# A change to a kernel

A Trainium2 kernel in raw Bass. Each change is traced through the code before it is run; then its result is given, and at the end why.

## The inputs

From the reference program:

~~~python
D_MODEL = 1024
BATCH = 1
SEQ = 1024
DEPTH = 2
GRID_W = 64
N_META = 16
EPS = 1e-6
ATTN_HEADS = 8
ATTN_KV_HEADS = 2
HEAD_DIM = 128
KV_REP = ATTN_HEADS // ATTN_KV_HEADS
ROPE_AXIS_DIM = HEAD_DIM // 2
ROPE_THETA = 10000.0
Q_BLOCK = 128
ATTN_WIDTH = ATTN_HEADS * HEAD_DIM
KV_WIDTH = ATTN_KV_HEADS * HEAD_DIM
S5_WIDTH = D_MODEL
S5_GROUP = 16
S5_GROUPS = S5_WIDTH // S5_GROUP
S5_STATE = 64
EVEN_IN_WIDTH = 2 * ATTN_WIDTH + 2 * KV_WIDTH + 2 * S5_WIDTH
EVEN_SPLITS = (ATTN_WIDTH, ATTN_WIDTH + KV_WIDTH, ATTN_WIDTH + 2 * KV_WIDTH,
               2 * ATTN_WIDTH + 2 * KV_WIDTH, 2 * ATTN_WIDTH + 2 * KV_WIDTH + S5_WIDTH)
MLSTM_WIDTH = 2 * D_MODEL
MLSTM_HEADS = 8
MLSTM_HEAD_V = MLSTM_WIDTH // MLSTM_HEADS
MLSTM_HEAD_QK = MLSTM_HEAD_V // 2
CONV_W = 5
CHUNK = 64
PAD_FRONT = CHUNK - N_META
NEG_BIG = -1e9
N_EVEN = (DEPTH + 1) // 2
N_ODD = DEPTH // 2
kernel_name = 'hybrid_attn_s5_mlstm_encoder'
~~~

The reference program's inputs, by name, type and shape:

~~~text
x: float32 [1, 1024, 1024]
meta_tokens: float32 [16, 1024]
norm_pre: float32 [2, 1024]
norm_post: float32 [2, 1024]
w_in_even: float32 [1, 1024, 4608]
q_norm: float32 [1, 128]
k_norm: float32 [1, 128]
ssm_a_re: float32 [1, 2, 64, 64]
ssm_a_im: float32 [1, 2, 64, 64]
ssm_log_dt: float32 [1, 2, 64]
ssm_b_re: float32 [1, 2, 64, 64, 16]
ssm_b_im: float32 [1, 2, 64, 64, 16]
ssm_c_re: float32 [1, 2, 64, 16, 64]
ssm_c_im: float32 [1, 2, 64, 16, 64]
ssm_d: float32 [1, 1024]
w_glu: float32 [1, 1024, 1024]
b_glu: float32 [1, 1024]
w_out_even: float32 [1, 2048, 1024]
w_in_odd: float32 [1, 1024, 4096]
conv_w: float32 [1, 5, 2048]
conv_b: float32 [1, 2048]
w_q: float32 [1, 8, 256, 128]
w_k: float32 [1, 8, 256, 128]
w_v: float32 [1, 8, 256, 256]
w_igate: float32 [1, 2, 2048, 8]
b_igate: float32 [1, 2, 8]
w_fgate: float32 [1, 2, 2048, 8]
b_fgate: float32 [1, 2, 8]
w_ogate: float32 [1, 2048, 2048]
b_ogate: float32 [1, 2048]
head_norm: float32 [1, 2048]
mlstm_skip: float32 [1, 2048]
w_out_odd: float32 [1, 2048, 1024]
~~~

## The kernel

This version passes the check below. Parts that the changes do not touch are left out, as marked.

~~~python
from contextlib import ExitStack, contextmanager
import math
import numpy as np
import concourse.bass as bass
from concourse import mybir
D = 1024
L = 1040
META = 16
P = 128
KC = D // P
HEADS, KV, HD = 8, 2, 128
G, GP, NS = 64, 16, 64
T = P // GP
CH = L // T
GB = 8
W2 = 2048
MH, MV, MK = 8, 256, 128
# ... lines 18 to 41 left out
class Signal:
    def __init__(self, sem, per=1, credit=0):
        self.sem, self.per, self.credit = sem, per, credit
    def start(self, eng):
        eng.sem_inc(self.sem, self.credit)
    def wait(self, eng, i, k):
        eng.wait_ge(self.sem, i * self.per + (k + self.credit))
class Steps:
    def __init__(self, eng, sem):
        self.eng, self.sem, self.n, self.base = eng, sem, 0, 0
# ... lines 52 to 61 left out
    def loop(self, count, per):
        before = self.n
        with self.eng.Fori(0, count) as i:
            self.n, self.base = 0, i * per + before
            yield i
            assert self.n == per, (self.n, per)
        self.n, self.base = before + count * per, 0
def trunk(nc, a, out):
    outer = ExitStack()
    Stage.finished = []
    with outer:
# ... lines 73 to 76 left out
        d = dict(
# ... lines 78 to 82 left out
            tab=dram("tab", G // GB, P, 2, 2, GB // 2 * T * GP),
            tab_in=dram("tab_in", EARLY, P, 2, 2, GB // 2 * T * GP),
# ... lines 85 to 136 left out
class Stage:
# ... lines 138 to 141 left out
    def sb(self, name, shape, dtype=F32):
        Stage.count += 1
        return self.stack.enter_context(self.nc.sbuf_tensor(f"{name}_{Stage.count}", shape, dtype))
# ... lines 145 to 147 left out
    def sem(self, name):
        Stage.count += 1
        self.sems.append(self.nc.alloc_semaphore(f"{name}_{Stage.count}"))
        return self.sems[-1]
    def flag(self, name, per=1, credit=0):
        return Signal(self.sem(name), per, credit)
# ... lines 154 to 167 left out
def constants(nc, top, a, c):
    NA = sum(n for _, n in COLS_A)
    c["ident"] = top.sb("ident", [P, P])
# ... lines 171 to 174 left out
    with stage(nc) as s:
        ra, rb = s.sb("ra", [P, P]), s.sb("rb", [P, P])
        pt = s.ps("pt", 512)
        loaded, turned = s.sem("params_loaded"), s.sem("turned")
        with nc.Block() as block:
            @block.sync
            def _(sp):
                sp.dma_start(c["ident"][:, :], a["ident"]).then_inc(loaded, 16)
# ... lines 183 to 189 left out
            def _(dve):
                nc.vector.memset(c["ones"][:, :], 1.0)
                nc.vector.memset(c["eps"][:, :], EPS)
                dve.wait_ge(turned, 1)
                half = c["head_norm"]
                nc.vector.tensor_copy(c["cols_a"][:, 0:half], pt[:, 0:half])
                nc.vector.tensor_scalar(c["cols_a"][:, half:NA], pt[:, half:NA], 0.5, None, ALU.mult)
                nc.vector.tensor_copy(c["conv_w"][:, :], pt[:, 128:128 + CONV * 16])
            @block.tensor
            def _(pe):
                pe.wait_ge(loaded, 16 * (len(COLS_A) + 2))
                nc.tensor.transpose(pt[:, 0:NA], ra[0:NA, :], c["ident"][0:NA, 0:NA])
                nc.tensor.transpose(pt[:, 128:128 + CONV * 16], rb[0:CONV * 16, :],
                                    c["ident"][0:CONV * 16, 0:CONV * 16]).then_inc(turned, 1)
    a_cols = c["cols_a"]
    c["col"] = lambda name, i: a_cols[:, c[name] + i:c[name] + i + 1]
class Weights:
    def __init__(self, nc, s, units, raw, loaded, tiles=None):
# ... lines 208 to 212 left out
        self.split = s.flag("w_split", per=2 * units, credit=4)
        self.used = s.flag("w_used", per=units, credit=2)
        self.steps = s.sem("split_steps")
    def load(self, sp, i, u, source):
        self.split.wait(sp, i, 2 * (u - 1))
        half = self.tiles[u] // 2
        for part in range(2):
            tiles = slice(part * half, (part + 1) * half)
            sp.dma_start(self.raw[:, u % 2, tiles, :], source[:, tiles, :]).then_inc(self.loaded[u % 2][part], 16)
    def split_all(self, gp, turns, ones):
        self.split.start(gp)
        do = Steps(gp, self.steps)
        with do.loop(turns, 2 * self.units) as i:
            for u in range(self.units):
                b, half = u % 2, self.tiles[u] // 2
                for part in range(2):
                    gp.wait_ge(self.loaded[b][part], i * (8 * self.units) + 16 * (u // 2 + 1))
                    if part == 0:
                        self.used.wait(gp, i, u - 1)
                    tiles = slice(part * half, (part + 1) * half)
                    hi, lo, raw = self.hi[:, b, tiles], self.lo[:, b, tiles], self.raw[:, b, tiles]
                    one = ones[:, 0:1].unsqueeze(2).broadcast_to([P, half, P])
                    do(self.nc.gpsimd.tensor_tensor(hi, raw, one, ALU.mult))
                    self.nc.gpsimd.tensor_tensor(lo, raw, hi.bitcast(F32), ALU.subtract).then_inc(self.split.sem, 1)
    def product(self, pe, i, u, region, x, first=True, last=True, between=None):
        b, kc = u % 2, self.tiles[u]
        for k in range(kc):
            if k % (kc // 2) == 0:
                self.split.wait(pe, i, 2 * u + 1 + k // (kc // 2))
            hi, lo = x(k)
            for w, z in ((self.hi, lo), (self.hi, hi), (self.lo, hi)):
                for off, n in PIECES:
                    ins = self.nc.tensor.matmul(region[:, PO + off:PO + off + n], w[:, b, k, :], z[:, off:off + n],
                                                start=(first and k == 0 and w is self.hi and z is lo),
                                                stop=(last and k == kc - 1 and w is self.lo))
            if between is not None and k < kc - 1:
                between(k)
        ins.then_inc(self.used.sem, 1)
        return ins
def pair(x):
    return lambda k: (x[0][:, k, :], x[1][:, k, :])
ROWS = []
# ... lines 255 to 261 stand in the diff
        sp.dma_start(dst[0:META - off, :], a["meta_tokens"][off:META, :]).then_inc(sem, 16)
        sp.dma_start(dst[META - off:m, :], a["x"][0:off + m - META, :]).then_inc(sem, 16)
        return 32
    sp.dma_start(dst[0:m, :], a["x"][off - META:off - META + m, :]).then_inc(sem, 16)
    return 16
def project_rows(nc, a, d, c, w_out, cat, layer, tiles, given, out=None, h=None):
    HK, SL, HQ = KC, 3, 2
    NQ = HK // HQ
    NTL = len(tiles)
    groups = [tiles[g:g + SL] for g in range(0, NTL, SL)]
    NG = len(groups)
    W = max(sum(m for _, m in g) for g in groups)
    more = h is not None
    NORMS = 2 if more else 1
    with stage(nc) as s:
        x = h if more else [s.sb(n, [P, HK, L], F32R) for n in ("x_hi", "x_lo")]
        w = [s.sb(n, [P, HK, D], F32R) for n in ("w_hi", "w_lo")]
        wr = given["w"]
        xr = given["x"] + [s.sb("x_raw", [P, HQ, W]) for q in range(len(given["x"]), NQ)]
        part, early = s.sb("part", [P, 2, D]), s.sb("early", [P, 2, D])
        resid, y = s.sb("resid", [P, 2, D]), s.sb("y", [P, 2, D])
        sq = s.sb("sq", [P, D])
# ... lines 284 to 287 left out
        wl = given["w_loaded"]
# ... lines 289 to 291 left out
        summed = s.sem("tile_summed")
# ... lines 293 to 298 left out
        scaled, turned = s.sem("rows_scaled"), s.sem("rows_turned")
# ... lines 300 to 307 left out
        with nc.Block() as block:
            @block.sync
            def _(sp):
# ... lines 311 to 317 left out
                def load_w(at):
                    if at >= 2:
                        sp.wait_ge(wl_done, 2 * (at - 1))
                    sp.dma_start(wr[:, at % 2, :], wv[at]).then_inc(wl[at % 2], 16)
# ... lines 322 to 334 left out
                for j in range(NORMS):
                    name, at = (("norm_post", layer), ("norm_pre", layer + 1))[j]
                    sp.dma_start(gain[:, j, :], a[name][at * D:(at + 1) * D].unsqueeze(0).broadcast_to([P, D])
# ... lines 338 to 372 left out
            def _(gp):
                for at in range(2 * HK):
                    gp.wait_ge(wh_done, at + 1)
                    for n in range(2):
                        cols = slice(n * 512, n * 512 + 512)
                        nc.gpsimd.tensor_tensor(w[1][:, at % HK, cols], wr[:, at % 2, cols],
                                                w[0][:, at % HK, cols].bitcast(F32), ALU.subtract).then_inc(wl_done, 1)
            @block.tensor
            def _(pe):
# ... lines 382 to 395 left out
                def turn_rows(t):
# ... lines 397 to 400 left out
                    for k in range(KC):
                        at = (k // 4) * 512 + (k % 4) * m
                        ins = nc.tensor.transpose(turn[:, at:at + m], y[0:m, t % 2, k * P:(k + 1) * P],
                                                  c["ident"][0:m, 0:m])
                        if k % 4 == 3:
                            ins.then_inc(turned, 1)
# ... lines 407 to 417 left out
                for hf in range(2):
                    for k in range(1 - hf, HK):
                        pe.wait_ge(xl_done, hf * NG * HK + k + 1)
                        pe.wait_ge(wl_done, 2 * (hf * HK + k + 1))
                        for t in range(SL):
# ... lines 423 to 425 left out
                            if k == HK - 1:
                                ins.then_inc(summed, 1)
                    for t in range(SL, NTL):
# ... lines 429 to 434 left out
                        ins.then_inc(summed, 1)
# ... lines 436 to 439 left out
            def _(act):
                def w_hi(hf, k):
                    at = hf * HK + k
                    act.wait_ge(wl[at % 2], 16 * (at // 2 + 1))
                    if hf:
                        if k < HK - 1:
                            act.wait_ge(w_used, k + 1)
                        else:
                            act.wait_ge(summed, NTL)
                    nc.scalar.activation(w[0][:, k, :], wr[:, at % 2, :], ACT.Copy).then_inc(wh_done, 1)
                def x_hi(hf, g, ks=range(HK)):
                    off, n = group_cols(g)
                    for k in ks:
                        if k % HQ == 0:
                            act.wait_ge(xl[k // HQ], 16 * (hf * NG + g + 1))
                            if hf and k == 0:
                                act.wait_ge(summed, min((g + 1) * SL, NTL))
                        nc.scalar.activation(x[0][:, k, off:off + n], xr[k // HQ][:, k % HQ, 0:n], ACT.Copy).then_inc(xh_done, 1)
                def part_copy(t):
                    m = tiles[t][1]
                    act.wait_ge(summed, t + 1)
                    if t >= 2:
                        act.wait_ge(part_stored[t % 2], 16 * (t // 2))
                    for n in range(2):
                        cols = slice(n * 512, n * 512 + 512)
                        nc.scalar.activation(part[0:m, t % 2, cols], slot[t % SL][0:m, cols],
                                             ACT.Copy).then_inc(part_copied, 1)
# ... lines 467 to 475 left out
                def split_h(t):
                    off, m = tiles[t]
                    for n in range(2):
                        act.wait_ge(turned, 2 * t + n + 1)
                        nc.scalar.activation(h[0][:, 4 * n:4 * n + 4, off:off + m],
                                             turn[:, 512 * n:512 * n + 4 * m].rearrange("p (k t) -> p k t", k=4),
                                             ACT.Copy).then_inc(hi_done, 1)
# ... lines 483 to 513 left out
            def _(dve):
                v = nc.vector
                do = Steps(dve, steps)
                for hf in range(2):
                    for g in range(NG):
                        off, n = group_cols(g)
                        for k in range(HK):
                            dve.wait_ge(xh_done, (hf * NG + g) * HK + k + 1)
                            v.tensor_tensor(x[1][:, k, off:off + n], xr[k // HQ][:, k % HQ, 0:n],
                                            x[0][:, k, off:off + n].bitcast(F32), ALU.subtract).then_inc(xl_done, 1)
# ... lines 524 to 528 left out
                def make(t):
                    off, m = tiles[t]
                    b = t % 2
                    dve.wait_ge(summed, NTL + t + 1)
                    dve.wait_ge(tile_loaded[b], loads_until(t))
                    if more and t >= 2:
                        dve.wait_ge(turned, 2 * t - 2)
                    for n in range(2):
                        cols = slice(n * 512, n * 512 + 512)
                        v.tensor_tensor(y[0:m, b, cols], slot[(NTL + t) % SL][0:m, cols], early[0:m, b, cols],
                                        ALU.add).then_inc(added, 1)
# ... lines 540 to 542 left out
                    v.tensor_tensor(resid[0:m, b, :], y[0:m, b, :], resid[0:m, b, :], ALU.add).then_inc(made, 1)
# ... lines 544 to 547 left out
                def lower(t):
                    off, m = tiles[t]
                    for n in range(2):
                        dve.wait_ge(hi_done, 2 * t + n + 1)
                        v.tensor_tensor(h[1][:, 4 * n:4 * n + 4, off:off + m],
                                        turn[:, 512 * n:512 * n + 4 * m].rearrange("p (k t) -> p k t", k=4),
                                        h[0][:, 4 * n:4 * n + 4, off:off + m].bitcast(F32),
                                        ALU.subtract).then_inc(lo_done, 1)
# ... lines 556 to 560 left out
def s5_tensors(s, room):
    t = {}
    t["B"] = room[:, 0:2 * G * GP].rearrange("p (q g n) -> p q g n", q=2, g=G)
    at = 2 * G * GP
    for name in ("pw_in", "pw_out"):
# ... lines 566 to 577 left out
def load_given(eng, a, given):
    loaded = given["loaded"]
    for r in range(2):
        rows = slice(r * NS, (r + 1) * NS)
        for q, part in enumerate(("re", "im")):
            eng.dma_start(given["a"][:, q, rows], a["ssm_a_" + part][r]).then_inc(loaded, 16)
        eng.dma_start(given["log_dt"][rows, :],
                      a["ssm_log_dt"][r:r + 1, :].broadcast_to([NS, G])).then_inc(loaded, 16)
    for j in range(T):
        eng.dma_start(given["d"][:, j, :], a["ssm_d"].rearrange("(g p) -> g p", p=GP)).then_inc(loaded, 16)
def load_matrices(eng, a, given):
    for r in range(2):
        rows = slice(r * NS, (r + 1) * NS)
        for q, part in enumerate(("re", "im")):
            eng.dma_start(given["b"][rows, q, :, :],
                          a["ssm_b_" + part][r].rearrange("g n p -> n g p")).then_inc(given["b_loaded"], 16)
            eng.dma_start(given["c"][:, q, :, rows],
                          a["ssm_c_" + part][r].rearrange("(k g) q n -> (g q) k n", k=KC)).then_inc(given["c_loaded"], 16)
def complex_table(eng, do, out, tmp, pw, x, sign, groups=GB):
    v, tt = eng, eng.tensor_tensor
    def p(q):
        return pw[:, q].rearrange("p s g -> p g s").unsqueeze(3).broadcast_to([P, groups, T, GP])
    def y(q):
        return x[:, q].unsqueeze(2).broadcast_to([P, groups, T, GP])
    do.free(tt(tmp[:, 0], p(0), y(0), ALU.mult))
    do(tt(tmp[:, 1], p(1), y(1), ALU.mult))
    do(tt(out[:, 0], tmp[:, 0], tmp[:, 1], ALU.subtract))
    do.free(tt(tmp[:, 0], p(0), y(1 if sign > 0 else 2), ALU.mult))
    do(tt(tmp[:, 1], p(1), y(0), ALU.mult))
    return tt(out[:, 1], tmp[:, 0], tmp[:, 1], ALU.add if sign > 0 else ALU.subtract)
# ... lines 608 to 623 stand in the diff
        uv = d["u"].rearrange("s p g c -> (s p) g c")
        with nc.Block() as block:
            @block.sync
# ... lines 627 to 638 stand in the diff
                    sp.dma_start(us[:, g, :], uv[:, g, :]).then_inc(loaded[n % 2], 16)
# ... lines 640 to 655 stand in the diff
                summed.start(pe)
# ... lines 657 to 674 stand in the diff
                        for q in range(2):
                            cols = slice(q * CH, (q + 1) * CH)
                            nc.tensor.matmul(zp[g % 4][f, cols], wl[:, g, q, f], us[:, nb * GB + g, :],
                                             start=True, stop=True)
                            last = nc.tensor.matmul(zp[g % 4][r, cols], wl[:, g, q, r], us[:, nb * GB + g, ::-1],
                                                    start=True, stop=True)
# ... lines 681 to 696 stand in the diff
                            nc.scalar.activation(
                                t["Z"][:, 1:CH + 1, :, gg].rearrange("p c q g -> p q (c g)"),
                                zp[g % 4][:, 0:2 * CH].rearrange("p (q c) -> p q c", q=2),
                                ACT.Copy).then_inc(stored.sem, 1)
def s5_scan(nc, gp, t, tmp, steps, turns):
    do = Steps(gp, steps)
    tt = nc.gpsimd.tensor_tensor
    with do.loop(CH // 2, 6) as i:
        for b in range(2):
            now = t["Z"][:, bass.ds(i * 2 + b, 1), :, :]
            nxt = t["Z"][:, bass.ds(i * 2 + (b + 1), 1), :, :].rearrange("p k q g -> p (k q) g")
            gp.sem_inc(turns, 1)
            do(tt(tmp[:, :, :, :], now.broadcast_to([P, 2, 2, G]),
                  t["step"][:, :, :].rearrange("p (o q) g -> p o q g", o=2), ALU.mult))
            do(tt(nxt, nxt, tmp[:, :, 0, :], ALU.add))
            gp.sem_inc(turns, 1)
            do(tt(nxt, nxt, tmp[:, :, 1, :], ALU.add))
TABLE_STEPS = 4 + 2 * 6
def s5_outputs(nc, a, c, d, t, vt, given):
    BACK = (T - 1) * GP
    K = 2 * BACK + GP
    HALF = GB // 2
    NB = G // GB
    with stage(nc) as s:
# ... lines 721 to 723 left out
        table = s.sb("tab", [P, 4, 2, GB, T, GP])
# ... lines 725 to 732 left out
        tab_loaded, set_apart = [s.sem(f"table_loaded{b}") for b in range(4)], s.sem("b_set_apart")
# ... lines 734 to 742 left out
        with nc.Block() as block:
            @block.sync
            def _(sp):
# ... lines 746 to 757 left out
                def load_table(n):
                    if n >= 4:
                        sp.wait_ge(done, (n - 3) * GB)
                    sp.dma_start(table[:, n % 4].rearrange("p q g s f -> p (q g s f)"),
                                 d["tab"][n].rearrange("p q h x -> p (q h x)")).then_inc(tab_loaded[n % 4], 16)
# ... lines 763 to 783 left out
                for b in range(2):
                    for part in range(2):
                        k = slice(part * KC // 2, (part + 1) * KC // 2)
# ... lines 787 to 793 left out
            def _(dve):
                v = nc.vector
                do = Steps(dve, steps)
                f, r = slice(0, NS), slice(NS, P)
                def set_b_apart(n):
                    g = slice(n * GB, (n + 1) * GB)
                    if n >= 2:
                        dve.wait_ge(lag, 2 * (n - 1))
                    v.tensor_copy(apart[f, n % 2, :, :, 0:GP], t["B"][f, :, g, :])
                    v.tensor_copy(apart[r, n % 2, :, :, 32:32 + GP], t["B"][r, :, g, :]).then_inc(set_apart, 1)
# ... lines 804 to 806 left out
                do(v.tensor_tensor(diag[:, :, :], t["skip"][0:GP, :].unsqueeze(2).broadcast_to([GP, G, GP]),
                                   c["ident"][0:GP, 0:GP].unsqueeze(1).broadcast_to([GP, G, GP]), ALU.mult))
                def lags(n):
                    for m in range(2):
# ... lines 811 to 816 left out
                        v.tensor_tensor(dst[:, :, BACK:BACK + GP],
                                        zero[m][0:GP, 0:HALF * GP].rearrange("p (g k) -> p g k", g=HALF),
                                        diag[:, n * GB + m * HALF:n * GB + (m + 1) * HALF, :], ALU.add)
# ... lines 820 to 835 left out
            def _(pe):
                flat = "p t q -> p (t q)"
                def lags(n):
                    for m in range(GB):
                        h, at = m // HALF, m % HALF
                        if m == 0:
                            pe.wait_ge(set_apart, n + 1)
                            pe.wait_ge(tab_loaded[n % 4], 16 * (n // 4 + 1))
# ... lines 844 to 846 left out
                        for q in range(2):
                            nc.tensor.matmul(zero[h][0:GP, at * GP:(at + 1) * GP], t["B"][:, q, n * GB + m, :],
                                             t["C"][:, 2 * q, n * GB + m, :], start=(q == 0), stop=(q == 1))
                        for q in range(2):
                            last = nc.tensor.matmul(ends[h][0:32 + GP, at * P:(at + 1) * P], apart[:, n % 2, q, m, :],
                                                    table[:, n % 4, q, m].rearrange(flat),
# ... lines 853 to 855 left out
                def mix(n):
                    b = n % 2
                    pe.wait_ge(u_loaded[b], 16 * (n // 2 + 1))
                    for half in range(2):
                        pe.wait_ge(gathered[half], n + 1)
                    pe.wait_ge(windowed[b], 16 * T * (n // 2 + 1))
                    for m in range(GB):
# ... lines 863 to 867 left out
                        for q in range(2):
                            last = nc.tensor.matmul(o, table[:, n % 4, q, m].rearrange(flat), rhs[:, b, m, q, :],
# ... lines 870 to 878 left out
            def _(gp):
                rows = slice(NS, P)
# ... lines 881 to 911 left out
class UnitWeights:
# ... lines 913 to 919 left out
    def load(self, sp, u, source):
        half = self.tiles[u] // 2
        for part in range(2):
            if u >= 2:
                sp.wait_ge(self.split, 2 * (u - 2) + (part + 1 if self.tiles[u] == self.tiles[u - 2] else 2))
            tiles = slice(part * half, (part + 1) * half)
            sp.dma_start(self.raw[:, u % 2, tiles, :], source[:, tiles, :]).then_inc(self.loaded[u % 2][part], 16)
    def split_half(self, gp, u, part, ones):
        half = self.tiles[u] // 2
# ... lines 929 to 936 left out
        self.nc.gpsimd.tensor_tensor(lo, raw, hi.bitcast(F32), ALU.subtract).then_inc(self.split, 1)
# ... lines 938 to 957 left out
def front(nc, a, c, d, h, t, kr, vt):
# ... lines 959 to 972 left out
    HG = GB // 2
# ... lines 974 to 980 left out
    with stage(nc) as s:
# ... lines 982 to 991 left out
        more = s.sb("table", [P, 2 * HG * T * GP])
# ... lines 993 to 1014 left out
        scaled, turned = s.sem("rows_scaled"), s.sem("rows_turned")
# ... lines 1016 to 1037 left out
        with nc.Block() as block:
            @block.sync
            def _(sp):
# ... lines 1041 to 1056 left out
                sp.dma_start(gain, a["norm_pre"][0:D].unsqueeze(0).broadcast_to([P, D])).then_inc(gain_loaded, 16)
# ... lines 1058 to 1064 left out
                def store_tables(u):
                    for n in made_after[u]:
                        sp.wait_ge(tabled, n + 1)
                        kind, m = jobs[n]
                        sp.dma_start(d["tab" if kind == "out" else "tab_in"][m // 2, :, :, m % 2, :], tabs[n % 2].rearrange("p (q x) -> p q x", q=2)).then_inc(tab_stored[n % 2], 16)
# ... lines 1070 to 1092 left out
            def _(pe):
                def turn(n):
                    m = ROWS[n][1]
                    pe.wait_ge(scaled, n + 1)
                    for k in range(KC):
# ... lines 1098 to 1102 left out
                        if k % 4 == 3:
                            ins.then_inc(turned, 1)
# ... lines 1105 to 1153 left out
                for n, one in enumerate(rest):
                    if n == 6:
# ... lines 1156 to 1158 left out
                            nc.tensor.transpose(bank[0][:, q * G:(q + 1) * G], a_in[:, q, :], c["ident"][0:G, 0:G])
                        nc.tensor.transpose(bank[0][:, 2 * G:3 * G], d_rows[:, :, :].rearrange("g s p -> g (s p)"),
                                            c["ident"][0:G, 0:G]).then_inc(a_turned, 1)
# ... lines 1162 to 1173 left out
            def _(act):
                def split_h(n):
                    off, m = ROWS[n]
                    for b in range(2):
                        act.wait_ge(turned, 2 * n + b + 1)
                        nc.scalar.activation(h[0][:, 4 * b:4 * b + 4, off:off + m],
                                             bank[b][:, 0:4 * m].rearrange("p (k t) -> p k t", k=4),
                                             ACT.Copy).then_inc(hi_done, 1)
                def piece(u, p):
# ... lines 1183 to 1187 left out
                    if kind == "u":
                        if p == 0 and u >= 2:
                            act.wait_ge(u_stored[b], 16 * GB * (u // 2))
                        nc.scalar.activation(st[:, b, :, off // T:(off + m) // T].rearrange("p s c -> p c s"),
                                             src.rearrange("p (c s) -> p c s", s=T), ACT.Copy).then_inc(read, 1)
# ... lines 1193 to 1196 left out
                    elif kind in "kq":
# ... lines 1198 to 1208 left out
                        act.sem_inc(read, 1)
                    elif kind == "v":
# ... lines 1211 to 1214 left out
                        nc.scalar.activation(vf[:, off:off + m], src, ACT.Copy).then_inc(v_copied, 1)
                        act.wait_ge(v_copied, NP * n + p + 1)
                        act.sem_inc(read, 1)
# ... lines 1218 to 1229 left out
                def values_out(n, part):
# ... lines 1231 to 1233 left out
                    nc.scalar.activation(vt[0:m, t0:t1, n, 0:HD],
                                         bank[b][0:m, 0:(t1 - t0) * P].rearrange("p (t f) -> p t f", f=P),
                                         ACT.Copy).then_inc(v_out, 1)
                def finish(u):
                    if u in norm_at:
# ... lines 1239 to 1241 left out
                        if kind == "k":
                            nc.scalar.activation(kr[0][:, n, :], resn, ACT.Copy).then_inc(k_hi, 1)
# ... lines 1244 to 1289 left out
            def _(dve):
                v = nc.vector
                do = Steps(dve, steps)
                def lower(n):
                    off, m = ROWS[n]
                    for b in range(2):
                        dve.wait_ge(hi_done, 2 * n + b + 1)
                        v.tensor_tensor(h[1][:, 4 * b:4 * b + 4, off:off + m],
                                        bank[b][:, 0:4 * m].rearrange("p (k t) -> p k t", k=4),
                                        h[0][:, 4 * b:4 * b + 4, off:off + m].bitcast(F32),
                                        ALU.subtract).then_inc(lo_done, 1)
                dve.wait_ge(gain_loaded, 16)
                for n in range(NTL + 1):
                    if n < NTL:
# ... lines 1304 to 1306 left out
                        if n >= 2:
                            dve.wait_ge(turned, 2 * n - 2)
# ... lines 1309 to 1315 left out
                def tt(o, i0, i1, op):
                    do(v.tensor_tensor(o, i0, i1, op))
# ... lines 1318 to 1328 left out
                dve.sem_inc(asked, 1)
# ... lines 1330 to 1345 left out
                dve.sem_inc(asked, 1)
# ... lines 1347 to 1384 left out
                    do.free(v.tensor_copy(t["pw_in"][f, e, :, :], pw[f, T - 1 - e, :, :]))
                    do.free(v.tensor_copy(t["pw_in"][r, e, :, :], pw[r, e, :, :]))
# ... lines 1387 to 1407 left out
                dve.sem_inc(tables_done, 1)
# ... lines 1409 to 1415 left out
                def normalise(u):
# ... lines 1417 to 1431 left out
                    dve.sem_inc(normed, 1)
                def gate(u):
                    g = gate_at[u]
                    for p, (off, m) in enumerate(PIECES):
# ... lines 1436 to 1438 left out
                        dve.sem_inc(gated, 1)
                def build(n):
# ... lines 1441 to 1446 left out
                    half = slice(m * HG, (m + 1) * HG)
                    power, x, sign = ("pw_out", "C", -1) if kind == "out" else ("pw_in", "B", 1)
# ... lines 1449 to 1451 left out
                    dve.sem_inc(tabled, 1)
# ... lines 1453 to 1461 left out
def heads(nc, c, d, kr, vt, t):
# ... lines 1463 to 1473 left out
        at = (n + 2) * NT + (NT * (i + 1) - 1) // PARTS[n % 2][2]
# ... lines 1475 to 1484 left out
    with stage(nc) as s:
# ... lines 1486 to 1488 left out
        sb = s.sb("prob", [P, NB, NT, WIDE])
# ... lines 1490 to 1497 left out
        tt, found, sp_done = s.sem("maximum_turned"), s.sem("maximum_found"), s.sem("maximum_spread")
# ... lines 1499 to 1508 left out
        with nc.Block() as block:
# ... lines 1510 to 1540 left out
            def _(pe):
# ... lines 1542 to 1600 left out
                def turn_rows(w, n):
# ... lines 1602 to 1607 left out
                    nc.tensor.transpose(region(n - 1, NT)[:, 0:m], o_row[0:m, w % 3, :],
                                        c["ident"][0:m, 0:m]).then_inc(tu, 1)
# ... lines 1610 to 1623 left out
            def _(act):
                def leading(n):
# ... lines 1626 to 1629 left out
                    nc.scalar.activation(q[0][:, cols], qf[:, cols], ACT.Copy).then_inc(hid, 1)
                def keep(n, j):
# ... lines 1632 to 1635 left out
                    nc.scalar.activation(sb[0:kn, n % NB, j, 0:width],
                                         region(n, j)[0:kn, START[n % 2]:START[n % 2] + width],
                                         ACT.Copy).then_inc(kept, 1)
                def power(n, j):
# ... lines 1640 to 1643 left out
                def take_rows(w):
                    m = PARTS[spot[w][0] % 2][3]
                    act.wait_ge(pv, w + 1)
                    nc.scalar.activation(o_raw[0:m, w % 2, :], o_slot(w)[0:m, :], ACT.Copy).then_inc(taken, 1)
# ... lines 1648 to 1669 left out
            def _(dve):
                v = nc.vector
                do = Steps(dve, steps)
                def rest(n):
                    cols = columns(n, 1)
                    dve.wait_ge(hid, n + 1)
                    v.tensor_tensor(q[1][:, cols], qf[:, cols], q[0][:, cols].bitcast(F32),
                                    ALU.subtract).then_inc(q_done, 1)
# ... lines 1678 to 1700 left out
                def lower(n, j):
# ... lines 1702 to 1707 left out
                    v.tensor_tensor(x, x, region(n, NT + 1)[0:kn, at:at + width], ALU.subtract).then_inc(low, 1)
# ... lines 1709 to 1739 left out
def s5_glu(nc, a, c, d, given):
    with stage(nc) as s:
# ... lines 1742 to 1757 left out
        with nc.Block() as block:
            @block.sync
            def _(sp):
# ... lines 1761 to 1763 left out
                for i in range(KC // 2):
                    for b in range(2):
                        if i:
                            weights.load(sp, i, b, glu[:, :, i * 256 + b * P:i * 256 + (b + 1) * P])
                        gated.wait(sp, i, b - 1)
                        sp.dma_start(gate[:, b, :], d["gb"][i * 2 + b]).then_inc(gl[b], 16)
                weights.split.wait(sp, KC // 2, 0)
# ... lines 1771 to 1781 left out
            def _(pe):
# ... lines 1783 to 1786 left out
                with pe.Fori(0, KC // 2) as i:
                    for b in range(2):
                        sig.wait(pe, i, b - 1)
                        weights.product(pe, i, b, reg[b], rows)
            @block.scalar
            def _(act):
# ... lines 1793 to 1795 left out
                for j in range(KC):
                    act.wait_ge(yl[j], 16)
                    nc.scalar.activation(yr[0][:, j, :], yin[j], ACT.Copy).then_inc(hid, 1)
                with act.Fori(0, KC // 2) as i:
                    for b in range(2):
                        weights.used.wait(act, i, b + 1)
                        gated.wait(act, i, b - 1)
# ... lines 1803 to 1805 left out
                    for b in range(2):
                        gated.wait(act, i, b + 1)
                        act.dma_start(d["cat"][i * 2 + (KC + b)], out[:, b, :]).then_inc(stored[b].sem, 16)
                for b in range(2):
                    stored[b].wait(act, KC // 2, 0)
            @block.vector
            def _(dve):
                gated.start(dve)
                do = Steps(dve, steps)
                for j in range(KC):
                    dve.wait_ge(hid, j + 1)
                    nc.vector.tensor_tensor(yr[1][:, j, :], yin[j], yr[0][:, j, :].bitcast(F32),
                                            ALU.subtract).then_inc(lod, 1)
                for i in range(KC // 2):
                    for b in range(2):
                        dve.wait_ge(gl[b], i * 16 + 16)
                        stored[b].wait(dve, i, 0)
# ... lines 1823 to 1825 left out
                        sig.wait(dve, i, b + 1)
# ... lines 1827 to 1841 left out
def conv_gates(nc, a, c, d, h, weights, listed, count, raw, sz0):
    EDGE = CONV // 2
    N = NT - 1
    F, B = slice(0, MH), slice(32, 40)
    units = listed[0:count]
    at = {unit: u for u, unit in enumerate(units)}
    with stage(nc) as s:
# ... lines 1849 to 1877 left out
        with nc.Block() as block:
# ... lines 1879 to 1958 left out
            def _(act):
                act.wait_ge(cleared, 1)
                for n, name in enumerate(("igate", "fgate")):
                    for r in range(2):
# ... lines 1963 to 1965 left out
                        act.dma_start(bias[rows:rows + MH, :],
                                      a["b_" + name][r].unsqueeze(1)).then_inc(gates_loaded, 16)
                def value_copy(i, t):
# ... lines 1969 to 1972 left out
                    nc.scalar.activation(vs[0:m, t, :], vp[t % 2][0:m, 0:MV], ACT.Copy).then_inc(v_copied, 1)
# ... lines 1974 to 1976 left out
                def piece(u, j):
# ... lines 1978 to 1981 left out
                    if kind == "x":
# ... lines 1983 to 1986 left out
                        nc.scalar.activation(dst, src, ACT.Copy).then_inc(piece_read, 1)
                    elif kind == "z":
                        nc.scalar.activation(xm[:, 0, b, off:off + n], src, ACT.Sigmoid)
                        nc.scalar.activation(sz0[:, b, off:off + n], src, ACT.Copy).then_inc(piece_read, 1)
# ... lines 1991 to 2007 left out
                def high(i, b):
# ... lines 2009 to 2011 left out
                    nc.scalar.activation(xh[0][:, b, :], xc[:, i % 2, b, :], ACT.Copy).then_inc(xh_hi, 1)
                for u, (kind, i, b) in enumerate(units):
                    p = MH if kind == "z" else i
                    first, second = kind in "xz" and b == 0, kind in "xz" and b == 1
# ... lines 2016 to 2053 left out
            def _(dve):
# ... lines 2055 to 2086 left out
                def low(i, b):
                    dve.wait_ge(xh_hi, 2 * i + b + 1)
                    v.tensor_tensor(xh[1][:, b, :], xc[:, i % 2, b, :], xh[0][:, b, :].bitcast(F32),
                                    ALU.subtract).then_inc(xh_lo, 1)
# ... lines 2091 to 2139 left out
def mlstm_z(nc, a, c, d, h, weights, units, first, hs, raw, sz0):
    LS, WS, FLOOR = 0, 1, 2
    R = 40
    F, B = slice(0, MH), slice(32, 40)
# ... lines 2144 to 2150 left out
    with stage(nc) as s:
# ... lines 2152 to 2180 left out
        kvl = [s.sem(f"kv{b}_loaded") for b in range(2)]
# ... lines 2182 to 2187 left out
        root_done, scaled, turned = s.sem("root_done"), s.sem("h_scaled"), s.sem("h_turned")
# ... lines 2189 to 2219 left out
        with nc.Block() as block:
            @block.sync
            def _(sp):
# ... lines 2223 to 2238 left out
                def load_rows_of(j):
                    sp.dma_start(qk[:, :, :], d["qk"][j].rearrange("n p t -> p n t")).then_inc(qkl, 16)
                    sp.dma_start(bmb[:, :, :], d["bm"][:, j:j + 1, :].rearrange("r h t -> h r t")
                                 .broadcast_to([P, 2, L])).then_inc(bml, 16)
# ... lines 2243 to 2271 left out
                for r in range(2):
                    sp.dma_start(endb[:, r, :, :, :].rearrange("p h e t -> p (h e t)"),
                                 d["ends"][r].rearrange("h e t -> (h e t)").unsqueeze(0)
                                 .broadcast_to([P, MH * 2 * NT])).then_inc(endl, 16)
# ... lines 2276 to 2302 left out
            def _(pe):
# ... lines 2304 to 2353 left out
                def turn(j, n):
# ... lines 2355 to 2362 left out
                            last = nc.tensor.transpose(dst, hs[0:m, t, f * P:(f + 1) * P], c["ident"][0:m, 0:m])
                    last.then_inc(turned, 1)
# ... lines 2365 to 2392 left out
            def _(act):
                do = Steps(act, asteps)
                def high(k):
# ... lines 2396 to 2398 left out
                    nc.scalar.activation(h[0][:, k, :], sz[1][:, k % 2, :], ACT.Copy).then_inc(x_hi, 1)
                def keep_half(u, p):
# ... lines 2401 to 2405 left out
                    nc.scalar.activation(sz0[:, b, off:off + n], zb[(NP * u + p) % 2][:, 0:n],
                                         ACT.Copy).then_inc(o_read, 1)
# ... lines 2408 to 2508 left out
            def _(gp):
                def masked(j, t):
# ... lines 2511 to 2515 left out
                    nc.gpsimd.tensor_tensor(D_[0:m, g % 2, :, 0:m], bmb[0:m, :, off:off + m], masks[0:m, :, 0:m],
                                            ALU.add).then_inc(dm_done, 1)
# ... lines 2518 to 2542 left out
            def _(dve):
                v = nc.vector
                do = Steps(dve, steps)
                def take_z(u, p):
# ... lines 2547 to 2550 left out
                    v.scalar_tensor_tensor(dst, dst, 1.0, zb[(NP * u + p) % 2][:, 0:n],
                                           ALU.add, ALU.mult).then_inc(z_read, 1)
                def add(j, n, dst, src, t, r):
# ... lines 2554 to 2559 left out
                    dve.sem_inc(u_added, 1)
                def denominators(g):
# ... lines 2562 to 2571 left out
                    dve.sem_inc(den_done, 1)
                def both_halves(g):
# ... lines 2574 to 2576 left out
                    v.scalar_tensor_tensor(hs[0:m, t, :], bank(g, 1)[0:m, 0:MV], rd[0:m, 1:2], hf[0:m, :],
                                           ALU.mult, ALU.add).then_inc(hs_done, 1)
# ... lines 2579 to 2587 left out
                def gate_tails(j):
                    m = TILES[N][1]
                    dve.wait_ge(turned, 3 * j + 3)
# ... lines 2591 to 2600 left out
                def low(k):
                    dve.wait_ge(x_hi, k + 1)
                    v.tensor_tensor(h[1][:, k, :], sz[1][:, k % 2, :], h[0][:, k, :].bitcast(F32),
                                    ALU.subtract).then_inc(x_lo, 1)
# ... lines 2605 to 2608 left out
                dve.sem_inc(ones_set, 1)
# ... lines 2610 to 2640 left out
                dve.sem_inc(asked, 1)
                take_z(*next(taken))
                dve.wait_ge(answered, 1)
                dve.sem_inc(rows_ready, 1)
# ... lines 2645 to 2688 left out
def ogate(nc, a, c, d, h, weights, first, sz0, given):
# ... lines 2690 to 2692 left out
    at = {unit: first + u for u, unit in enumerate(order)}
    with stage(nc) as s:
# ... lines 2695 to 2705 left out
        with nc.Block() as block:
# ... lines 2707 to 2747 left out
            def _(act):
                for k in range(KC):
                    act.dma_start(buf[:, k, :], d["xc"][KC + k]).then_inc(xl[k], 16)
                for k in range(KC):
                    act.wait_ge(xl[k], 16)
                    nc.scalar.activation(x[0][:, k, :], buf[:, k, :], ACT.Copy).then_inc(x_hi, 1)
# ... lines 2754 to 2800 left out
def rope_swap():
    swap = np.zeros((HD, HD), np.float32)
    half = HD // 4
# ... lines 2804 to 2843 left out
~~~

## The check

Each version is built for the chip and then run in the instruction-level simulator with its race detector on. The run must end, and the outputs must be finite and agree with the reference within bounds. A version can fail by a data race, a semaphore race, a deadlock, NaN or inf, wrong values, a read of memory that it has not written, or a refusal by the build. The simulator fills memory that was never written with NaN and refuses most reads of bytes that still belong to an earlier tile.

## Change 1, to the kernel above

~~~diff
--- before.py
+++ after.py
@@ -255,7 +255,7 @@
 for _m in (112, 112, 128, 112, 112, 128, 112, 112, 112):
     ROWS.append((sum(n for _, n in ROWS), _m))
 FIRST_COLS = 352
-EARLY = 2
+EARLY = 4
 LAST_ROWS = [(META + i * P, P) for i in range((L - META) // P)]
 def load_rows(sp, a, dst, off, m, sem):
     if off < META:
@@ -608,16 +608,16 @@
 def s5_states(nc, c, d, t):
     with stage(nc) as s:
         us = s.sb("us", [P, G, CH])
-        table = s.sb("tab", [P, 2, 2, GB, T, GP])
+        table = s.sb("tab", [P, EARLY, 2, GB, T, GP])
         tmp = s.sb("tmp", [P, 2, GB, T, GP])
         wl = s.sb("w_in", [P, GB, 2, P])
         tp = [s.ps(f"tp{b}", 512) for b in range(2)]
         zp = [s.ps(f"zp{b}", 512) for b in range(4)]
         loaded = [s.sem(f"u_loaded{b}") for b in range(2)]
-        tab_loaded = s.sem("table_loaded")
+        tab_loaded = [s.sem(f"table_half{half}_loaded") for half in range(2)]
         built = s.flag("table_built")
         turned = s.flag("turned", per=4, credit=8)
-        copied = s.flag("weights_copied", per=4, credit=4)
+        copied = [s.flag(f"weights_copied{odd}", per=2, credit=2) for odd in range(2)]
         summed = s.flag("summed", per=GB, credit=GB)
         stored = s.flag("stored", per=GB, credit=GB)
         steps = s.sem("dve_steps")
@@ -627,12 +627,12 @@
             def _(sp):
                 for n in range(G // GB):
                     if n < EARLY:
-                        if n:
-                            sp.wait_ge(tab_loaded, 16 * n)
-                        if n >= 2:
-                            sp.wait_ge(turned.sem, turned.per * (n - 1) + turned.credit)
-                        sp.dma_start(table[:, n % 2].rearrange("p q g s f -> p (q g s f)"),
-                                     d["tab_in"][n].rearrange("p q h x -> p (q h x)")).then_inc(tab_loaded, 16)
+                        for half in range(2):
+                            if n:
+                                sp.wait_ge(tab_loaded[half], 16 * n)
+                            g = slice(half * GB // 2, (half + 1) * GB // 2)
+                            sp.dma_start(table[:, n, :, g].rearrange("p q g s f -> p q (g s f)"),
+                                         d["tab_in"][n][:, :, half, :]).then_inc(tab_loaded[half], 16)
                     if n >= 2:
                         sp.wait_ge(loaded[n % 2], 16 * (n // 2))
                     g = slice(n * GB, (n + 1) * GB)
@@ -640,16 +640,34 @@
             @block.vector
             def _(dve):
                 do = Steps(dve, steps)
+                tt = nc.vector.tensor_tensor
+                def table_step(n, i):
+                    g = slice(n * GB, (n + 1) * GB)
+                    q, second = divmod(i, 3)
+                    out = table[:, n % EARLY, q]
+                    if i == 0:
+                        turned.wait(dve, n - EARLY, 4)
+                    if second == 2:
+                        do(tt(out, tmp[:, 0], tmp[:, 1], ALU.add if q else ALU.subtract))
+                        if q:
+                            dve.sem_inc(built.sem, 1)
+                    else:
+                        power = t["pw_in"][:, :, second, g].rearrange("p s g -> p g s").unsqueeze(3)
+                        x = t["B"][:, second ^ q, g, :].unsqueeze(2)
+                        do(tt(tmp[:, second], power.broadcast_to([P, GB, T, GP]),
+                              x.broadcast_to([P, GB, T, GP]), ALU.mult))
+                copied[1].start(dve)
                 do.free(nc.vector.memset(t["Z"][:, 0, :, :], 0.0))
-                with do.loop((G // GB - EARLY) // 2, 12) as i:
-                    for b in range(2):
-                        n = i * 2 + b + EARLY
-                        turned.wait(dve, n, -4)
-                        g = bass.ds(n * GB, GB)
-                        do(complex_table(nc.vector, do, table[:, b], tmp,
-                                         t["pw_in"][:, :, :, g].rearrange("p s q g -> p q s g"),
-                                         t["B"][:, :, g, :], 1))
-                        dve.sem_inc(built.sem, 1)
+                for nb in range(G // GB):
+                    for m in range(4):
+                        at = 4 * (nb - 1) + m
+                        if 0 <= at < 6 * (G // GB - EARLY):
+                            table_step(EARLY + at // 6, at % 6)
+                        if m % 2:
+                            turned.wait(dve, nb, m + 1)
+                            summed.wait(dve, nb, 2 * m + 2 - GB)
+                            nc.vector.tensor_copy(wl[:, 2 * m:2 * m + 2, :, :].rearrange("p g q m -> p (g q m)"),
+                                                  tp[1][:, :]).then_inc(copied[1].sem, 1)
             @block.tensor
             def _(pe):
                 turned.start(pe)
@@ -657,18 +675,19 @@
                 f, r = slice(0, NS), slice(NS, P)
                 for nb in range(G // GB):
                     b = nb % 2
-                    if nb < EARLY:
-                        pe.wait_ge(tab_loaded, 16 * (nb + 1))
-                    else:
+                    if nb >= EARLY:
                         built.wait(pe, nb - EARLY, 1)
                     for m in range(4):
-                        copied.wait(pe, nb, m - 1)
+                        if nb < EARLY and m % 2 == 0:
+                            pe.wait_ge(tab_loaded[m // 2], 16 * (nb + 1))
+                        copied[m % 2].wait(pe, nb, m // 2)
                         for n in range(4):
                             g, q = 2 * m + n // 2, n % 2
                             last = nc.tensor.transpose(tp[m % 2][:, n * P:(n + 1) * P],
-                                                       table[:, b, q, g].rearrange("p s q -> p (s q)"), c["ident"][:, :])
+                                                       table[:, nb % EARLY, q, g].rearrange("p s q -> p (s q)"), c["ident"][:, :])
                         last.then_inc(turned.sem, 1)
-                    copied.wait(pe, nb, 4)
+                    for odd in copied:
+                        odd.wait(pe, nb, 2)
                     pe.wait_ge(loaded[b], 16 * (nb // 2 + 1))
                     for g in range(GB):
                         stored.wait(pe, nb, g - 3)
@@ -681,16 +700,16 @@
                         last.then_inc(summed.sem, 1)
             @block.scalar
             def _(act):
-                copied.start(act)
+                copied[0].start(act)
                 stored.start(act)
                 with act.Fori(0, G // GB // 2) as i:
                     for b in range(2):
                         nb = i * 2 + b
-                        for m in range(4):
+                        for m in (0, 2):
                             turned.wait(act, nb, m + 1)
                             summed.wait(act, nb, 2 * m + 2 - GB)
                             nc.scalar.activation(wl[:, 2 * m:2 * m + 2, :, :].rearrange("p g q m -> p (g q m)"),
-                                                 tp[m % 2][:, :], ACT.Copy).then_inc(copied.sem, 1)
+                                                 tp[0][:, :], ACT.Copy).then_inc(copied[0].sem, 1)
                         for g in range(GB):
                             summed.wait(act, nb, g + 1)
                             gg = bass.ds(nb * GB + g, 1)
~~~

### Trace

1. The diff, hunk by hunk.
 - `EARLY` goes from 2 to 4. This resizes the DRAM tensor `tab_in` and changes which batches of `s5_states` are loaded rather than built.
 - Allocations: `table` gets `EARLY` slots instead of 2, `tab_loaded` becomes two semaphores, one per half, and `copied` becomes two flags with per=2, credit=2.
 - Sync: each early table is loaded in two halves, into `table[:, n, :, g]`, with the wait on `turned` removed.
 - Vector: the dynamic loop becomes an unrolled one, with `table_step` interleaved with copies of `tp[1]` into `wl` for odd m.
 - Tensor: waits on the half semaphores and on the two `copied` flags, and table slot `nb % EARLY`.
 - Scalar: copies only m = 0 and 2, from `tp[0]`.

2. `EARLY`. `tab_in` has shape [4, P, 2, 2, 512], since `GB // 2 * T * GP` = 4 * 8 * 16 = 512. The writer is `store_tables` in `front`, to `[m // 2, :, :, m % 2, :]`. The list `jobs` is left out, so which tables go to `tab_in` is not seen. Nothing printed fixes the number 2 there.

3. Space. One slot is 2 * 8 * 8 * 16 * 4 = 8192 bytes per partition, so `table` goes from 16384 to 32768. The tensors alive outside this stage are not printed, so no total can be formed.

4. The sync loads. The destination is `table[:, n, :, g].rearrange("p q g s f -> p q (g s f)")`, with `g = slice(half * GB // 2, (half + 1) * GB // 2)`.
 - For half 0, g is 0:4, and for half 1 it is 4:8. The view is [P, 2, 4, 8, 16].
 - In elements, f steps 1, s steps 16, g steps 128, and q steps 8 * 128 = 1024.
 - Can (q g s f) be one dimension? The inner three merge to a run of 4 * 128 = 512 elements. To merge q as well, its step would have to be 512, but it is 1024, because four other groups lie between the two runs. An access pattern dimension is one step and one count, so no such dimension exists.
 - In the removed line the view was `table[:, n % 2]` with all eight groups, where q's step 1024 equals 8 * 128 and the merge is legal. The new slice over g takes that away.

5. The other side of the same transfer. The source is `d["tab_in"][n][:, :, half, :]`, which has shape [P, 2, 512]. The destination is [P, 2, 512], three dimensions as well. The removed line flattened both sides to two dimensions, and `store_tables` gives both sides "p q x". So the operand shapes agree: 128 x 2 x 512 on both sides. The Trainium skill does not say how a builder reacts to a merge of q with the sliced g.

6. The load semaphores, for the rest of the protocol. Before load n of a half, sync waits `tab_loaded[half]` for 16 * n, so only one transfer per semaphore is in flight, and the tensor engine waits for 16 * (nb + 1) at m = 0 (half 0, groups 0 to 3) and m = 2 (half 1, groups 4 to 7). The transposes of m = 0, 1 read groups 0 to 3. This agrees with the Trainium skill's page on DMA, where only the full 16 means that the data has landed. Four slots for four early tables mean no overwrite by a load, so the removed `turned` wait is not missed.

7. `table_step` values. For q = 0 the products are power 0 times B 0 and power 1 times B 1, subtracted. For q = 1 they are power 0 times B 1 and power 1 times B 0, added. This matches `complex_table` with sign 1. Each step goes through `do`, which elsewhere in the code orders dependent steps; its body is left out. `tmp[:, 0]` at i = 3 is rewritten after the step i = 2 that read it.

8. Slot reuse and order on Vector. Step number `at` = 4 * (nb - 1) + m runs 0 to 23 over nb = 1 to 6.
 - Table 4 starts at nb = 1, m = 0 with `turned.wait(dve, 0, 4)`, value 12, which is credit 8 plus the four transposes of batch 0. The vector copies of batch 0 precede it, so the tensor engine can get there.
 - Table 6 starts at nb = 4, m = 0 and waits 20, batch 2 done. It ends at `at` = 17, nb = 5, m = 1.
 - Table 7 starts at `at` = 18, nb = 5, m = 2, waits 24, batch 3 done, and ends at nb = 6, m = 3.
 - The tensor engine at nb = 6 needs `built` at 3, and at nb = 7 needs 4. Both are produced before Vector waits for a transpose of those batches. There is no cycle.

9. The `copied` flags. For nb = 0: m = 0 and 1 wait for 2, the credits, and m = 2 and 3 wait for 3, one copy of the same bank. The closing waits ask for 4, two copies each. At nb = 7 these are 16, 17 and 18, of a final 2 + 16 = 18. Bank `tp[0]` is read by Scalar only and `tp[1]` by Vector only, and neither is rewritten before its copy has counted.

10. `wl`. Scalar writes groups 0, 1, 4, 5 and Vector 2, 3, 6, 7, disjoint. `summed.wait(dve, nb, 2 * m + 2 - GB)` at nb = 1, m = 3 asks for 16, the credit 8 plus all eight sums of batch 0, so groups 6 and 7 are free. The copies read PSUM and write SBUF in fp32, legal for VectorE.

11. Steps 6 to 10 leave the synchronisation sound. The likely fault is in step 4: q cannot be one dimension with the sliced g, since no single step covers both. It would be met on every schedule, when the first load is emitted. The forecast is a refusal while the kernel is being built. The remaining doubt is a builder that accepts the view.

Verdict before the run: the build refuses it (chance of passing: 7 in 100).

### Result

The version passed the check.

## Why change 1 passed

A near version deadlocked:

~~~text
DeadlockException: Deadlock detected!
simulate(): machine quiescent with 15 timeline(s) still parked — deadlock:
  Core 0: PE waits for DVE, DVE waits for PE.
  The program has branches, so an instruction said to be still to come may never run.
  Core 0: PE is stuck at I-5550 (Matmult, kernel.py:686): weights_copied1_118 (Sem127) is 2 and must be >= 3. DVE I-5431 (TensorCopy, kernel.py:669) would add 1, but comes 3 instructions after I-5425, where DVE is stuck; 15 more instructions would add to it.
[cut]
~~~

From that version to this one:

~~~diff
--- before.py
+++ after.py
@@ -661,6 +661,6 @@
                 for nb in range(G // GB):
                     for m in range(4):
-                        at = 4 * nb + m
-                        if at < 6 * (G // GB - EARLY):
+                        at = 4 * (nb - 1) + m
+                        if 0 <= at < 6 * (G // GB - EARLY):
                             table_step(EARLY + at // 6, at % 6)
                         if m % 2:
~~~

The riskiest place is the Vector stream. It now builds tables and also copies `tp[1]`, which the tensor engine needs before it can finish a batch.

`table_step` opens each table with `turned.wait(dve, n - EARLY, 4)`. For table 4 that is 12: the credit of 8 plus all four transpose groups of batch 0. Group m = 3 first waits in `copied[m % 2].wait(pe, nb, m // 2)` for 3, the credit of 2 plus Vector's copy of m = 1.

The line that keeps it right is `at = 4 * (nb - 1) + m` with `0 <= at`. Batch 0 builds nothing, so both of its `tp[1]` copies are issued before table 4. The m = 3 copy itself waits for 12, so the table's wait is already met.

The near version had `at = 4 * nb + m`. Its wait for 12 came at nb = 0, m = 0, ahead of the m = 1 copy, when `turned` could reach only 11. The message shows this: PE needs `weights_copied1_118` at 3 and has 2, while the TensorCopy that would add 1 comes after the instruction where DVE is stuck. The rule is in the code: each engine's stream stops at its wait.

On a chip. No chip run of this version is shown, and a pass in the simulator leaves that open.

The trace in hindsight. Step 4 went wrong. It counted against `table[:, n, :, g].rearrange("p q g s f -> p q (g s f)")` that q cannot merge with the sliced g, but that pattern leaves q out of the group.

The stride arithmetic was right (512 elements per run, 1024 between runs), but the view never asks for that merge. The pass shows that this builder accepts the transfer; how it represents it is not shown.

The printed code does show that the data fit: both sides hold 1024 elements per partition, q outermost and then 512 elements of one half, in the same order. The form of the view is no objection either: both sides are [P, 2, 512].

Step 8 had already visited the real danger and closed it correctly, and its counts hold, as do those of steps 9 and 10. Step 11 put an unsupported refusal above them.

To carry over. When an engine takes over copies that another engine waits for, check that no earlier wait in its stream needs the transposes those copies release. Do not forecast that the grouping in a sliced view is refused because no single step covers two of its dimensions, unless its pattern string groups those dimensions.
